# A change to a kernel

A Trainium2 kernel in Tile. Each change is traced through the code before it is run; then its result is given, and at the end why.

## The inputs

From the reference program:

~~~python
D_MODEL = 2048
BATCH = 1
SEQ = 256
DEPTH = 2
N_HEADS = 16
HEAD_DIM = 128
N_KV_HEADS = 4
Q_GROUP = N_HEADS // N_KV_HEADS
ATT_WIDTH = N_HEADS * HEAD_DIM
KV_WIDTH = N_KV_HEADS * HEAD_DIM
MOBA_BLOCK = 256
MOBA_TOPK = 3
Q_CHUNK = 128
SWA_WINDOW = 128
SWA_BLOCK = 128
NUM_BUCKETS = 32
MAX_DISTANCE = 128
D_FF = 5504
CONV_WIDTH = 3
N_A_LAYERS = DEPTH // 2
N_B_LAYERS = DEPTH - N_A_LAYERS
ALPHA = (2.0 * DEPTH) ** 0.25
BETA = (8.0 * DEPTH) ** -0.25
LN_EPS = 1e-5
NEG = -1e30
kernel_name = "yoco_moba_swa_convffn_deepnorm"
_drawn_inputs = setup_inputs
def setup_inputs(seed: int = 0) -> dict:
    key = jax.random.key(seed)
    ks = jax.random.split(key, 16)
    f32 = jnp.float32
    nrm = lambda k, shape, s: jax.random.normal(k, shape, f32) * s
    x = nrm(ks[0], (BATCH, SEQ, D_MODEL), 1.0)
    rel_bias = nrm(ks[1], (NUM_BUCKETS, N_HEADS), 0.5)
    qkv_scale = jnp.concatenate([jnp.ones((2 * ATT_WIDTH,), f32), jnp.full((ATT_WIDTH,), BETA, f32)])
    moba_w_qkv = nrm(ks[2], (N_A_LAYERS, D_MODEL, 3 * ATT_WIDTH), D_MODEL ** -0.5) * qkv_scale
    moba_w_o = nrm(ks[3], (N_A_LAYERS, ATT_WIDTH, D_MODEL), BETA * ATT_WIDTH ** -0.5)
    kv_scale = jnp.concatenate([jnp.ones((KV_WIDTH,), f32), jnp.full((KV_WIDTH,), BETA, f32)])
    swa_w_kv = nrm(ks[4], (D_MODEL, 2 * KV_WIDTH), D_MODEL ** -0.5) * kv_scale
    swa_w_q = nrm(ks[5], (N_B_LAYERS, D_MODEL, ATT_WIDTH), D_MODEL ** -0.5)
    swa_sinks = nrm(ks[6], (N_B_LAYERS, N_HEADS), 1.0)
    swa_w_o = nrm(ks[7], (N_B_LAYERS, ATT_WIDTH, D_MODEL), BETA * ATT_WIDTH ** -0.5)
    ffn_w_up = nrm(ks[8], (DEPTH, D_MODEL, 2 * D_FF), D_MODEL ** -0.5)
    ffn_conv_w = nrm(ks[9], (DEPTH, CONV_WIDTH, 2 * D_FF), CONV_WIDTH ** -0.5)
    ffn_conv_b = nrm(ks[10], (DEPTH, 2 * D_FF), 0.01)
    ffn_w_down = nrm(ks[11], (DEPTH, D_FF, D_MODEL), BETA * D_FF ** -0.5)
    ln_g = 1.0 + nrm(ks[12], (DEPTH, 2, D_MODEL), 0.02)
    ln_b = nrm(ks[13], (DEPTH, 2, D_MODEL), 0.02)
    return {"x": x, "rel_bias": rel_bias, "moba_w_qkv": moba_w_qkv, "moba_w_o": moba_w_o,
            "swa_w_kv": swa_w_kv, "swa_w_q": swa_w_q, "swa_sinks": swa_sinks, "swa_w_o": swa_w_o,
            "ffn_w_up": ffn_w_up, "ffn_conv_w": ffn_conv_w, "ffn_conv_b": ffn_conv_b,
            "ffn_w_down": ffn_w_down, "ln_g": ln_g, "ln_b": ln_b}
def setup_inputs(seed=0):
    import zlib
    import numpy as np
    out = dict(_drawn_inputs(seed))
    spreads = {}
    factors = {'swa_sinks': 25.728, 'ffn_conv_b': 8.0, 'rel_bias': 2.822, 'swa_w_q': 2.747}
    for name, (base, spread) in spreads.items():
        noise = np.random.default_rng([zlib.crc32(name.encode()), seed]).standard_normal(out[name].shape)
        drawn = base * np.exp(spread * noise) if base else spread * noise
        out[name] = __import__('jax').numpy.asarray(drawn.astype(out[name].dtype))
    for name, factor in factors.items():
        out[name] = (out[name] * factor).astype(out[name].dtype)
    return out
~~~

## The kernel

This version passes the check below.

~~~python
import math
from contextlib import ExitStack
import numpy as np
import concourse.bass as bass
import concourse.tile as tile
from concourse import mybir
from concourse.masks import make_identity
from concourse._compat import with_exitstack
F32 = mybir.dt.float32
F32R = mybir.dt.float32r
AF = mybir.ActivationFunctionType
ALU = mybir.AluOpType
AX = mybir.AxisListType
P = 128
T = 256
D = 2048
KB = D // P
NH = 16
KVH = 4
GRP = NH // KVH
DFF = 5504
FT = DFF // P
NCH = D // 512
NBUCKET = 32
MAXD = 128
WINDOW = 128
ALPHA = math.sqrt(2.0)
EPS = 1e-5
NEG = -1e30
SCALE = P ** -0.5
UL = 384
RAW_BUFS = 4
HALF_BUFS = 4
AHEAD = HALF_BUFS - 1
HW = 1024
@with_exitstack
def trunk(ctx: ExitStack, tc: tile.TileContext, wst, xT_in, x_in, relb, onehot, umask, sinks, conv, ln_g, ln_b, out):
    nc = tc.nc
    ctx.enter_context(tc.manual_schedule())
    const = ctx.enter_context(tc.tile_pool(name="const", bufs=1))
    wpool = ctx.enter_context(tc.tile_pool(name="wpool", bufs=RAW_BUFS))
    spool = ctx.enter_context(tc.tile_pool(name="spool", bufs=HALF_BUFS))
    psum = ctx.enter_context(tc.tile_pool(name="psum", bufs=4, space=bass.MemoryType.PSUM))
    dram = ctx.enter_context(tc.tile_pool(name="dram", bufs=1, space=bass.MemoryType.DRAM))
    stat = ctx.enter_context(tc.tile_pool(name="stat", bufs=4))
    gbp = ctx.enter_context(tc.tile_pool(name="gbp", bufs=1))
    n_halves = wst.shape[0]
    raws, halves = {}, {}
    todo = {"load": 0, "split": 0}
    def load_weights():
        u = todo["load"]
        if u < n_halves:
            raws[u] = wpool.tile([P, HW], F32, name="raw")
            nc.sync.dma_start(raws[u], wst[u])
            todo["load"] += 1
    def split_upto(i):
        while todo["split"] <= min(i, n_halves - 1):
            s = todo["split"]
            r = raws.pop(s)
            wh = spool.tile([P, HW], F32R, name="wh")
            wl = spool.tile([P, HW], F32R, name="wl")
            nc.scalar.activation(wh, r, AF.Copy)
            nc.vector.tensor_tensor(out=wl, in0=r, in1=wh.bitcast(F32), op=ALU.subtract)
            halves[s] = (wh, wl)
            todo["split"] += 1
            load_weights()
    slot = {"now": 0}
    agenda = {}
    def at(s, f, *a):
        agenda.setdefault(max(s, slot["now"]), []).append((f, a))
    def step():
        for f, a in agenda.pop(slot["now"], []):
            f(*a)
        slot["now"] += 1
    def flush():
        while agenda:
            step()
    nexth = {"i": 0}
    def take(ahead=AHEAD):
        i = nexth["i"]
        nexth["i"] += 1
        split_upto(i + ahead)
        return halves.pop(i)
    xT = const.tile([P, KB, 2 * T], F32R, name="xT")
    res = const.tile([P, 2, D], F32, name="res")
    with tc.tile_pool(name="x0", bufs=1) as x0p:
        xc = x0p.tile([P, KB, T], F32, name="xc")
        for k0, k1 in ((0, 2), (2, 4), (4, 8), (8, 12), (12, 16)):
            nc.sync.dma_start(xc[:, k0:k1], xT_in[:, k0:k1, :])
            if todo["load"] < RAW_BUFS:
                load_weights()
            nc.scalar.activation(xT[:, k0:k1, 0:T], xc[:, k0:k1], AF.Copy)
            nc.vector.tensor_tensor(out=xT[:, k0:k1, T:2 * T], in0=xc[:, k0:k1],
                                    in1=xT[:, k0:k1, 0:T].bitcast(F32), op=ALU.subtract)
            if k0 < 8:
                split_upto(todo["split"])
    def load_residual():
        for t in range(2):
            nc.gpsimd.dma_start(res[:, t, :], x_in[t * P:(t + 1) * P, :])
    at(24, load_residual)
    ident = const.tile([P, P], F32, name="ident")
    make_identity(nc, ident)
    eps = const.tile([P, 1], F32, name="eps")
    nc.vector.memset(eps, EPS)
    sk = const.tile([P, NH], F32, name="sk")
    nc.gpsimd.dma_start(sk, bass.AP(tensor=sinks.tensor, offset=sinks.offset, ap=[[0, P], [1, NH]]))
    nsk = const.tile([P, NH], F32, name="nsk")
    nc.vector.tensor_scalar(nsk, sk, -1.0, None, op0=ALU.mult)
    junk = const.tile([P, 1], F32, name="junk")
    ud = dram.tile([2, NH, UL], F32, name="ud")
    band = dram.tile([2, NH, P, 2 * P], F32, name="band")
    with tc.tile_pool(name="up", bufs=1) as up:
        rb = up.tile([NBUCKET, NH], F32, name="rb")
        nc.gpsimd.dma_start(rb, relb)
        oh = up.tile([NBUCKET, UL], F32, name="oh")
        nc.gpsimd.dma_start(oh, onehot)
        um = up.tile([NH, 2, UL], F32, name="um")
        nc.gpsimd.dma_start(um, umask)
        pu = psum.tile([P, 512], F32, name="at")
        nc.tensor.matmul(pu[:NH, :UL], rb, oh, start=True, stop=True)
        us = up.tile([NH, 2, UL], F32, name="us")
        for l in range(2):
            nc.vector.tensor_tensor(out=us[:, l], in0=pu[:NH, :UL], in1=um[:, l], op=ALU.add)
            nc.gpsimd.dma_start(ud[l], us[:, l])
    def spread_bias(l, h0, h1):
        a = ud[l, h0:h1, :]
        nc.gpsimd.dma_start(band[l, h0:h1], bass.AP(tensor=a.tensor, offset=a.offset + P - 1,
                                                    ap=[[UL, h1 - h0], [-1, P], [1, 2 * P]]))
    def load_bias(bias, l, h0, h1):
        nc.gpsimd.dma_start(bias[:, h0:h1, :], band[l, h0:h1].rearrange("h q j -> q h j"))
    def ws_unit(acc, ordered=True):
        def cols(w, j):
            return w[:, j * P:(j + 1) * P]
        o = acc[:, 0:T]
        if not ordered:
            pair = [take(AHEAD - i) for i in range(2)]
            for k in range(KB):
                wh, wl = pair[k // 8]
                nc.tensor.matmul(o, cols(wh, k % 8), xT[:, k, 0:T], start=(k == 0), stop=False)
                nc.tensor.matmul(o, cols(wl, k % 8), xT[:, k, 0:T], start=False, stop=False)
            for k in range(KB):
                nc.tensor.matmul(o, cols(pair[k // 8][0], k % 8), xT[:, k, T:2 * T], start=False, stop=(k == KB - 1))
            for i in range(2):
                step()
            return
        for hf in range(2):
            wh, wl = take()
            for j in range(8):
                k = hf * 8 + j
                nc.tensor.matmul(acc, cols(wh, j), xT[:, k, :], start=(k == 0), stop=False)
                nc.tensor.matmul(o, cols(wl, j), xT[:, k, 0:T], start=False, stop=(k == KB - 1))
            step()
    class Moving:
        def __init__(self, src, nk):
            self.src, self.nk, self.half, self.pos = src, nk, None, 0
        def block(self, ahead=AHEAD):
            if self.pos % 2 == 0:
                self.half = take(ahead)
            j = self.pos % 2
            self.pos += 1
            return [w[:, j * 512:(j + 1) * 512] for w in self.half]
        def mm(self, acc, k, t, wh, wl):
            sh = self.src[:, k, t * P:(t + 1) * P]
            sl = self.src[:, k, T + t * P:T + (t + 1) * P]
            nc.tensor.matmul(acc, sh, wh, start=(k == 0), stop=False)
            nc.tensor.matmul(acc, sh, wl, start=False, stop=False)
            nc.tensor.matmul(acc, sl, wh, start=False, stop=(k == self.nk - 1))
        def tilewise(self, accs, k, n, done):
            blocks = [self.block(AHEAD - i // 2) for i in range(n)]
            for t in range(2):
                for i, (wh, wl) in enumerate(blocks):
                    self.mm(accs[t], k + i, t, wh, wl)
                    if t and i % 2:
                        split_upto(nexth["i"] + i // 2)
                        step()
                done(t)
        def chunk(self, accs, early=None, late=None):
            k = 0
            if early:
                k = 2 * HALF_BUFS
                self.tilewise(accs, 0, k, early)
            last = min(2 * HALF_BUFS, self.nk) if late else 0
            if last:
                last -= (self.pos + self.nk - k - last) % 2
            while k < self.nk - last:
                wh, wl = self.block()
                for t in range(2):
                    self.mm(accs[t], k, t, wh, wl)
                k += 1
                if self.pos % 2 == 0:
                    step()
            if late:
                self.tilewise(accs, k, last, late)
    def acc_tile():
        return psum.tile([P, 512], F32, name="acc")
    def project_out(src, nk, li, after, preload):
        mv = Moving(src, nk)
        stats = stat.tile([P, 2, NCH, 6], F32, name="stats", bufs=1)
        gb = gbp.tile([P, 2, D], F32, name="gb")
        for i, a in enumerate((ln_g, ln_b)):
            nc.gpsimd.dma_start(gb[:, i], bass.AP(tensor=a.tensor, offset=a.offset + li * D, ap=[[0, P], [1, D]]))
        ag, rs = {}, {}
        def evac(n, t, acc):
            z = res[:, t, n * 512:(n + 1) * 512]
            nc.vector.scalar_tensor_tensor(z, z, ALPHA, acc, op0=ALU.mult, op1=ALU.add)
            nc.vector.bn_stats(stats[:, t, n, :], z)
        def moments(t):
            ag[t] = stat.tile([P, 2], F32, name="ag")
            nc.vector.bn_aggr(ag[t], stats[:, t, :, :])
            sd = stat.tile([P, 1], F32, name="sd")
            nc.scalar.activation(sd, ag[t][:, 1:2], AF.Sqrt, bias=eps, scale=1.0)
            if t:
                nc.scalar.activation(junk, eps, preload)
            rs[t] = stat.tile([P, 1], F32, name="rs")
            return sd
        def norm(t, c):
            cs = slice(c * 512, (c + 1) * 512)
            z = res[:, t, cs]
            nc.vector.scalar_tensor_tensor(z, z, ag[t][:, 0:1], gb[:, 0, cs], op0=ALU.subtract, op1=ALU.mult)
            nc.vector.scalar_tensor_tensor(z, z, rs[t], gb[:, 1, cs], op0=ALU.mult, op1=ALU.add)
            if not after:
                nc.sync.dma_start(out[t * P:(t + 1) * P, cs], z)
        def turn(t, c):
            pt = psum.tile([P, 512], F32, name="at")
            for j in range(4):
                k = 4 * c + j
                nc.tensor.transpose(pt[:, j * P:(j + 1) * P], res[:, t, k * P:(k + 1) * P], ident)
            nc.scalar.activation(xT[:, 4 * c:4 * c + 4, t * P:(t + 1) * P],
                                 pt.rearrange("p (a b) -> p a b", a=4), AF.Copy)
            return pt
        def low(t, c, pt):
            nc.vector.tensor_tensor(out=xT[:, 4 * c:4 * c + 4, T + t * P:T + (t + 1) * P],
                                    in0=pt.rearrange("p (a b) -> p a b", a=4),
                                    in1=xT[:, 4 * c:4 * c + 4, t * P:(t + 1) * P].bitcast(F32), op=ALU.subtract)
        def late(t):
            evac(NCH - 1, t, accs[t])
            if t == 0 or not after:
                sd = moments(t)
                nc.vector.reciprocal(rs[t], sd)
                for c in range(NCH):
                    norm(t, c)
                return
            pts = [turn(0, c) for c in range(2)]
            sd = moments(1)
            for c in range(2):
                low(0, c, pts[c])
            nc.vector.reciprocal(rs[1], sd)
            pts += [turn(0, c) for c in range(2, NCH)]
            norm(1, 0)
            low(0, 2, pts[2])
            norm(1, 1)
            low(0, 3, pts[3])
            norm(1, 2)
            norm(1, 3)
        for n in range(NCH):
            accs = [acc_tile(), acc_tile()]
            if n < NCH - 1:
                mv.chunk(accs)
                for t in range(2):
                    evac(n, t, accs[t])
            else:
                nc.scalar.activation(junk, eps, AF.Sqrt)
                mv.chunk(accs, late=late)
        def rest():
            pts = [turn(1, c) for c in range(NCH)]
            for c in range(NCH):
                low(1, c, pts[c])
        return rest
    def attention(pool, l, h, qk, vt, kT, bias, oT, s0):
        S = {}
        def scores():
            ps = psum.tile([P, 512], F32, name="at")
            nc.tensor.matmul(ps[:, 0:P], qk[:, 0:P], kT[:, 0:P], start=True, stop=True)
            nc.tensor.matmul(ps[:, P:3 * P], qk[:, P:2 * P], kT[:, 0:2 * P], start=True, stop=True)
            L = pool.tile([P, 3 * P], F32, name="L", bufs=3)
            nc.vector.scalar_tensor_tensor(L[:, 0:P], ps[:, 0:P], SCALE, bias[:, h, P:2 * P], op0=ALU.mult, op1=ALU.add)
            nc.vector.scalar_tensor_tensor(L[:, P:3 * P], ps[:, P:3 * P], SCALE, bias[:, h, :], op0=ALU.mult, op1=ALU.add)
            nm = stat.tile([P, 2], F32, name="nm")
            nc.vector.reduce_max(nm[:, 0:1], L[:, 0:P], axis=AX.X, negate=True)
            nc.vector.reduce_max(nm[:, 1:2], L[:, P:3 * P], axis=AX.X, negate=True)
            if l:
                nc.vector.tensor_scalar(nm, nm, nsk[:, h:h + 1], None, op0=ALU.min)
            sm = stat.tile([P, 2], F32, name="sm")
            nc.scalar.activation(L[:, 0:P], L[:, 0:P], AF.Exp, bias=nm[:, 0:1], scale=1.0, accum_out=sm[:, 0:1])
            nc.scalar.activation(L[:, P:3 * P], L[:, P:3 * P], AF.Exp, bias=nm[:, 1:2], scale=1.0, accum_out=sm[:, 1:2])
            if l:
                es = stat.tile([P, 2], F32, name="es")
                nc.scalar.activation(es, nm, AF.Exp, bias=sk[:, h:h + 1], scale=1.0)
                nc.vector.tensor_tensor(out=sm, in0=sm, in1=es, op=ALU.add)
            rs = stat.tile([P, 2], F32, name="rsm")
            nc.vector.reciprocal(rs, sm)
            nc.vector.tensor_scalar(L[:, 0:P], L[:, 0:P], rs[:, 0:1], None, op0=ALU.mult)
            nc.vector.tensor_scalar(L[:, P:3 * P], L[:, P:3 * P], rs[:, 1:2], None, op0=ALU.mult)
            S["L"] = L
        def transposes():
            pt = psum.tile([P, 512], F32, name="at")
            for j in range(3):
                nc.tensor.transpose(pt[:, j * P:(j + 1) * P], S["L"][:, j * P:(j + 1) * P], ident)
            PT = pool.tile([P, 3 * P], F32, name="PT", bufs=3)
            nc.scalar.activation(PT, pt[:, 0:3 * P], AF.Copy)
            S["PT"] = PT
        def values():
            po = psum.tile([P, 512], F32, name="at")
            PT = S["PT"]
            nc.tensor.matmul(po[:, 0:T], vt[:, 0, :], PT[:, 0:T], start=True, stop=False)
            nc.tensor.matmul(po[:, P:T], vt[:, 1, :], PT[:, T:T + P], start=False, stop=True)
            nc.scalar.activation(oT[:, h, 0:T], po[:, 0:T], AF.Copy)
            nc.vector.tensor_tensor(out=oT[:, h, T:2 * T], in0=po[:, 0:T], in1=oT[:, h, 0:T].bitcast(F32),
                                    op=ALU.subtract)
        at(s0 + 1, scores)
        at(s0 + 3, transposes)
        at(s0 + 4, values)
    def layer_attention(l, rest):
        with tc.tile_pool(name=f"att{l}", bufs=2) as pool:
            bias = pool.tile([P, NH, 2 * P], F32, name="bias", bufs=1)
            for i, h in enumerate(range(0, NH, 4)):
                at(slot["now"] + (8 - 4 * l) * i, spread_bias, l, h, h + 4)
                at(slot["now"] + (8 - 4 * l) * i, load_bias, bias, l, h, h + 4)
            oT = pool.tile([P, NH, 2 * T], F32R, name="oT", bufs=1)
            def v_group(early=None):
                mv = Moving(xT, KB)
                accs = [acc_tile(), acc_tile()]
                mv.chunk(accs, early=early)
                vt = pool.tile([P, 2, 512], F32, name="vt", bufs=1 if l else 2)
                for t in range(2):
                    nc.scalar.activation(vt[:, t, :], accs[t], AF.Copy)
                return vt
            def feat_unit(name, bufs):
                acc = acc_tile()
                ws_unit(acc)
                o = pool.tile([P, T], F32, name=name, bufs=bufs)
                nc.scalar.activation(o, acc[:, T:2 * T], AF.Copy)
                nc.vector.tensor_tensor(out=o, in0=acc[:, 0:T], in1=o, op=ALU.add)
                return o
            if l == 0:
                for g in range(NH // 4):
                    vt = v_group()
                    for j in range(4):
                        h = 4 * g + j
                        q = feat_unit("qT", 4)
                        k = feat_unit("kT", 4)
                        attention(pool, l, h, q, vt[:, :, j * P:(j + 1) * P], k, bias, oT, slot["now"])
            else:
                vt = v_group(lambda t: rest() if t == 0 else None)
                ks = [feat_unit("kT", KVH) for _ in range(KVH)]
                for h in range(NH):
                    q = feat_unit("qT", 4)
                    j = h // GRP
                    attention(pool, l, h, q, vt[:, :, j * P:(j + 1) * P], ks[j], bias, oT, slot["now"])
            return project_out(oT, NH, 2 * l, True, AF.Gelu_apprx_tanh)
    def layer_ffn(l, rest):
        with tc.tile_pool(name=f"ffn{l}", bufs=2) as pool:
            aT = pool.tile([P, FT, 2 * T], F32R, name="aT", bufs=1)
            cw = pool.tile([P, FT, 2, 4], F32, name="cw", bufs=1)
            nc.gpsimd.dma_start(cw, conv[l])
            rest()
            for i in range(FT):
                a = []
                for s in range(2):
                    first = i == 0 and s == 0
                    acc = acc_tile()
                    ws_unit(acc, not first)
                    w = cw[:, i, s, :]
                    h = acc[:, 0:T]
                    if not first:
                        h = pool.tile([P, T], F32, name="h")
                        nc.scalar.activation(h, acc[:, T:2 * T], AF.Copy)
                        nc.vector.tensor_tensor(out=h, in0=acc[:, 0:T], in1=h, op=ALU.add)
                    c = pool.tile([P, T], F32, name=f"c{s}")
                    nc.scalar.activation(c, h, AF.Identity, bias=w[:, 3:4], scale=w[:, 2:3])
                    nc.vector.scalar_tensor_tensor(c[:, 1:T], h[:, 0:T - 1], w[:, 1:2], c[:, 1:T], op0=ALU.mult, op1=ALU.add)
                    nc.vector.scalar_tensor_tensor(c[:, 2:T], h[:, 0:T - 2], w[:, 0:1], c[:, 2:T], op0=ALU.mult, op1=ALU.add)
                    if s == 0:
                        nc.scalar.activation(c, c, AF.Gelu_apprx_tanh)
                    a.append(c)
                nc.vector.tensor_tensor(out=a[0], in0=a[0], in1=a[1], op=ALU.mult)
                nc.scalar.activation(aT[:, i, 0:T], a[0], AF.Copy)
                nc.vector.tensor_tensor(out=aT[:, i, T:2 * T], in0=a[0], in1=aT[:, i, 0:T].bitcast(F32), op=ALU.subtract)
            return project_out(aT, FT, 2 * l + 1, l == 0, AF.Exp)
    rest = None
    for l in range(2):
        rest = layer_ffn(l, layer_attention(l, rest))
    flush()
def _bucket(d):
    n = np.maximum(d, 0)
    me = NBUCKET // 2
    nf = np.maximum(n, 1).astype(np.float32)
    large = me + (np.log(nf / np.float32(me)) / np.float32(math.log(MAXD / me)) * np.float32(NBUCKET - me)).astype(np.int32)
    return np.where(n < me, n, np.minimum(large, NBUCKET - 1))
def _consts():
    d = 2 * P - 1 - np.arange(UL)
    onehot = (_bucket(d)[None, :] == np.arange(NBUCKET)[:, None]).astype(np.float32)
    m0 = np.where(d >= 0, 0.0, NEG).astype(np.float32)
    m1 = np.where((d >= 0) & (d < WINDOW), 0.0, NEG).astype(np.float32)
    return onehot, np.broadcast_to(np.stack([m0, m1]), (NH, 2, UL)).copy()
def _still(w):
    k, n = w.shape
    return w.reshape(2, k // P // 2, P, n // P, P).transpose(3, 0, 2, 1, 4).reshape(n // P, 2, P, HW)
def _moving(w):
    k, n = w.shape
    b = w.reshape(k // P, P, n // 512, 512).transpose(2, 0, 1, 3).reshape(-1, 2, P, 512)
    return b.transpose(0, 2, 1, 3).reshape(-1, P, HW)
def _stream(w_qkv, w_o0, w_kv, w_q, w_o1, w_up, w_down):
    parts = []
    q, k, v = (w_qkv[:, i * D:(i + 1) * D] for i in range(3))
    for g in range(4):
        c = slice(512 * g, 512 * (g + 1))
        parts.append(_moving(v[:, c]))
        parts.append(np.stack([_still(q[:, c]), _still(k[:, c])], 1).reshape(-1, P, HW))
    def ffn(l):
        up = w_up[l]
        parts.append(np.stack([_still(up[:, :DFF]), _still(up[:, DFF:])], 1).reshape(-1, P, HW))
        parts.append(_moving(w_down[l]))
    parts.append(_moving(w_o0))
    ffn(0)
    parts.append(_moving(w_kv[:, 512:]))
    parts.append(_still(w_kv[:, :512]).reshape(-1, P, HW))
    parts.append(_still(w_q).reshape(-1, P, HW))
    parts.append(_moving(w_o1))
    ffn(1)
    return np.concatenate(parts, 0)
def kernel(**inputs):
    import concourse.bacc as _bacc
    from concourse.bass_utils import run_bass_kernel_spmd as _run
    a = {k: np.asarray(v) for k, v in inputs.items()}
    x = a["x"].reshape(T, D)
    onehot, umask = _consts()
    cv = np.concatenate([a["ffn_conv_w"], a["ffn_conv_b"][:, None, :]], 1)
    cv = cv.reshape(2, 4, 2, FT, P).transpose(0, 4, 3, 2, 1)
    host = {
        "wst": _stream(a["moba_w_qkv"][0], a["moba_w_o"][0], a["swa_w_kv"], a["swa_w_q"][0], a["swa_w_o"][0],
                       a["ffn_w_up"], a["ffn_w_down"]),
        "xT": x.reshape(T, KB, P).transpose(2, 1, 0),
        "x": x,
        "rel_bias": a["rel_bias"],
        "onehot": onehot,
        "umask": umask,
        "sinks": a["swa_sinks"],
        "conv": cv,
        "ln_g": a["ln_g"].reshape(4, D),
        "ln_b": a["ln_b"].reshape(4, D),
    }
    nc = _bacc.Bacc("TRN2", target_bir_lowering=False, num_devices=1)
    arrays, ap = {}, {}
    for name, v in host.items():
        v = np.ascontiguousarray(v)
        arrays[f"in_{name}_dram"] = v
        ap[name] = nc.dram_tensor(f"in_{name}_dram", v.shape, mybir.dt.from_np(v.dtype), kind="ExternalInput").ap()
    o = nc.dram_tensor("out_0_dram", (T, D), F32, kind="ExternalOutput").ap()
    with tile.TileContext(nc) as tc:
        trunk(tc, ap["wst"], ap["xT"], ap["x"], ap["rel_bias"], ap["onehot"], ap["umask"], ap["sinks"], ap["conv"],
              ap["ln_g"], ap["ln_b"], o)
    r = _run(nc, [arrays], core_ids=[0])
    return r.results[0]["out_0_dram"].reshape(1, T, D)
~~~

## The check

Each version is built for the chip and then run in the instruction-level simulator with its race detector on. The run must end, and the outputs must be finite and agree with the reference within bounds. A version can fail by a data race, a semaphore race, a deadlock, NaN or inf, wrong values, a read of memory that it has not written, or a refusal by the build. The simulator fills memory that was never written with NaN and refuses most reads of bytes that still belong to an earlier tile. Tile gives a tile its slot at its first write; tiles of one tag take their slots in the order in which the code first writes them, while other ready work may be reordered; a deadlock over slots is found when the kernel is built.

## Change 1, to the kernel above

~~~diff
--- before.py
+++ after.py
@@ -34,7 +34,7 @@
 AHEAD = HALF_BUFS - 1
 HW = 1024
 @with_exitstack
-def trunk(ctx: ExitStack, tc: tile.TileContext, wst, xT_in, x_in, relb, onehot, umask, sinks, conv, ln_g, ln_b, out):
+def trunk(ctx: ExitStack, tc: tile.TileContext, wst, xT_in, x_in, relb, onehot, umask, sinks, conv_in, ln_g, ln_b, out):
     nc = tc.nc
     ctx.enter_context(tc.manual_schedule())
     const = ctx.enter_context(tc.tile_pool(name="const", bufs=1))
@@ -65,21 +65,23 @@
             todo["split"] += 1
             load_weights()
     slot = {"now": 0}
-    agenda = {}
-    def at(s, f, *a):
-        agenda.setdefault(max(s, slot["now"]), []).append((f, a))
-    def step():
+    before, behind = {}, {}
+    def at(n, f, *a):
+        before.setdefault(slot["now"] + n, []).append((f, a))
+    def pe_at(n, f, *a):
+        behind.setdefault(slot["now"] + n, []).append((f, a))
+    def run(agenda):
         for f, a in agenda.pop(slot["now"], []):
             f(*a)
+    def step():
+        run(behind)
         slot["now"] += 1
-    def flush():
-        while agenda:
-            step()
     nexth = {"i": 0}
     def take(ahead=AHEAD):
         i = nexth["i"]
         nexth["i"] += 1
         split_upto(i + ahead)
+        run(before)
         return halves.pop(i)
     xT = const.tile([P, KB, 2 * T], F32R, name="xT")
     res = const.tile([P, 2, D], F32, name="res")
@@ -140,8 +142,11 @@
                 nc.tensor.matmul(o, cols(wl, k % 8), xT[:, k, 0:T], start=False, stop=False)
             for k in range(KB):
                 nc.tensor.matmul(o, cols(pair[k // 8][0], k % 8), xT[:, k, T:2 * T], start=False, stop=(k == KB - 1))
-            for i in range(2):
-                step()
+            step()
+            split_upto(nexth["i"])
+            run(before)
+            step()
+            split_upto(nexth["i"] + 1)
             return
         for hf in range(2):
             wh, wl = take()
@@ -171,8 +176,9 @@
                 for i, (wh, wl) in enumerate(blocks):
                     self.mm(accs[t], k + i, t, wh, wl)
                     if t and i % 2:
+                        step()
                         split_upto(nexth["i"] + i // 2)
-                        step()
+                        run(before)
                 done(t)
         def chunk(self, accs, early=None, late=None):
             k = 0
@@ -257,7 +263,7 @@
             if n < NCH - 1:
                 mv.chunk(accs)
                 for t in range(2):
-                    evac(n, t, accs[t])
+                    at(0, evac, n, t, accs[t])
             else:
                 nc.scalar.activation(junk, eps, AF.Sqrt)
                 mv.chunk(accs, late=late)
@@ -266,71 +272,83 @@
             for c in range(NCH):
                 low(1, c, pts[c])
         return rest
-    def attention(pool, l, h, qk, vt, kT, bias, oT, s0):
+    def attention(pool, l, h, qT, vt, kT, bias, oT):
+        at_tile = lambda: psum.tile([P, 512], F32, name="at")
+        L = pool.tile([P, 3 * P], F32, name="L", bufs=3)
+        PT = pool.tile([P, 3 * P], F32, name="PT", bufs=3)
+        nm = stat.tile([P, 2], F32, name="nm")
         S = {}
+        tiles = ((0, slice(0, P)), (1, slice(P, 3 * P)))
         def scores():
-            ps = psum.tile([P, 512], F32, name="at")
-            nc.tensor.matmul(ps[:, 0:P], qk[:, 0:P], kT[:, 0:P], start=True, stop=True)
-            nc.tensor.matmul(ps[:, P:3 * P], qk[:, P:2 * P], kT[:, 0:2 * P], start=True, stop=True)
-            L = pool.tile([P, 3 * P], F32, name="L", bufs=3)
-            nc.vector.scalar_tensor_tensor(L[:, 0:P], ps[:, 0:P], SCALE, bias[:, h, P:2 * P], op0=ALU.mult, op1=ALU.add)
-            nc.vector.scalar_tensor_tensor(L[:, P:3 * P], ps[:, P:3 * P], SCALE, bias[:, h, :], op0=ALU.mult, op1=ALU.add)
-            nm = stat.tile([P, 2], F32, name="nm")
-            nc.vector.reduce_max(nm[:, 0:1], L[:, 0:P], axis=AX.X, negate=True)
-            nc.vector.reduce_max(nm[:, 1:2], L[:, P:3 * P], axis=AX.X, negate=True)
+            S["ps"] = ps = at_tile()
+            nc.tensor.matmul(ps[:, 0:P], qT[:, 0:P], kT[:, 0:P], start=True, stop=True)
+            nc.tensor.matmul(ps[:, P:3 * P], qT[:, P:T], kT[:, 0:T], start=True, stop=True)
+        def logits():
+            for t, c in tiles:
+                nc.vector.scalar_tensor_tensor(L[:, c], S["ps"][:, c], SCALE, bias[:, h, (1 - t) * P:2 * P],
+                                               op0=ALU.mult, op1=ALU.add)
+                nc.vector.reduce_max(nm[:, t:t + 1], L[:, c], axis=AX.X, negate=True)
             if l:
                 nc.vector.tensor_scalar(nm, nm, nsk[:, h:h + 1], None, op0=ALU.min)
+        def softmax():
             sm = stat.tile([P, 2], F32, name="sm")
-            nc.scalar.activation(L[:, 0:P], L[:, 0:P], AF.Exp, bias=nm[:, 0:1], scale=1.0, accum_out=sm[:, 0:1])
-            nc.scalar.activation(L[:, P:3 * P], L[:, P:3 * P], AF.Exp, bias=nm[:, 1:2], scale=1.0, accum_out=sm[:, 1:2])
+            for t, c in tiles:
+                nc.scalar.activation(L[:, c], L[:, c], AF.Exp, bias=nm[:, t:t + 1], scale=1.0, accum_out=sm[:, t:t + 1])
             if l:
                 es = stat.tile([P, 2], F32, name="es")
                 nc.scalar.activation(es, nm, AF.Exp, bias=sk[:, h:h + 1], scale=1.0)
                 nc.vector.tensor_tensor(out=sm, in0=sm, in1=es, op=ALU.add)
             rs = stat.tile([P, 2], F32, name="rsm")
             nc.vector.reciprocal(rs, sm)
-            nc.vector.tensor_scalar(L[:, 0:P], L[:, 0:P], rs[:, 0:1], None, op0=ALU.mult)
-            nc.vector.tensor_scalar(L[:, P:3 * P], L[:, P:3 * P], rs[:, 1:2], None, op0=ALU.mult)
-            S["L"] = L
+            for t, c in tiles:
+                nc.vector.tensor_scalar(L[:, c], L[:, c], rs[:, t:t + 1], None, op0=ALU.mult)
         def transposes():
-            pt = psum.tile([P, 512], F32, name="at")
+            S["pt"] = pt = at_tile()
             for j in range(3):
-                nc.tensor.transpose(pt[:, j * P:(j + 1) * P], S["L"][:, j * P:(j + 1) * P], ident)
-            PT = pool.tile([P, 3 * P], F32, name="PT", bufs=3)
-            nc.scalar.activation(PT, pt[:, 0:3 * P], AF.Copy)
-            S["PT"] = PT
+                nc.tensor.transpose(pt[:, j * P:(j + 1) * P], L[:, j * P:(j + 1) * P], ident)
+        def probabilities():
+            nc.scalar.activation(PT, S["pt"][:, 0:3 * P], AF.Copy)
         def values():
-            po = psum.tile([P, 512], F32, name="at")
-            PT = S["PT"]
+            S["po"] = po = at_tile()
             nc.tensor.matmul(po[:, 0:T], vt[:, 0, :], PT[:, 0:T], start=True, stop=False)
             nc.tensor.matmul(po[:, P:T], vt[:, 1, :], PT[:, T:T + P], start=False, stop=True)
+        def outputs():
+            po = S["po"]
             nc.scalar.activation(oT[:, h, 0:T], po[:, 0:T], AF.Copy)
             nc.vector.tensor_tensor(out=oT[:, h, T:2 * T], in0=po[:, 0:T], in1=oT[:, h, 0:T].bitcast(F32),
                                     op=ALU.subtract)
-        at(s0 + 1, scores)
-        at(s0 + 3, transposes)
-        at(s0 + 4, values)
+        pe_at(0, scores)
+        at(1, logits)
+        at(2, softmax)
+        pe_at(2, transposes)
+        at(3, probabilities)
+        pe_at(3, values)
+        at(4, outputs)
     def layer_attention(l, rest):
         with tc.tile_pool(name=f"att{l}", bufs=2) as pool:
             bias = pool.tile([P, NH, 2 * P], F32, name="bias", bufs=1)
             for i, h in enumerate(range(0, NH, 4)):
-                at(slot["now"] + (8 - 4 * l) * i, spread_bias, l, h, h + 4)
-                at(slot["now"] + (8 - 4 * l) * i, load_bias, bias, l, h, h + 4)
+                at((8 - 4 * l) * i, spread_bias, l, h, h + 4)
+                at((8 - 4 * l) * i, load_bias, bias, l, h, h + 4)
             oT = pool.tile([P, NH, 2 * T], F32R, name="oT", bufs=1)
             def v_group(early=None):
                 mv = Moving(xT, KB)
                 accs = [acc_tile(), acc_tile()]
                 mv.chunk(accs, early=early)
                 vt = pool.tile([P, 2, 512], F32, name="vt", bufs=1 if l else 2)
-                for t in range(2):
-                    nc.scalar.activation(vt[:, t, :], accs[t], AF.Copy)
+                def evac():
+                    for t in range(2):
+                        nc.scalar.activation(vt[:, t, :], accs[t], AF.Copy)
+                at(0, evac)
                 return vt
             def feat_unit(name, bufs):
                 acc = acc_tile()
                 ws_unit(acc)
                 o = pool.tile([P, T], F32, name=name, bufs=bufs)
-                nc.scalar.activation(o, acc[:, T:2 * T], AF.Copy)
-                nc.vector.tensor_tensor(out=o, in0=acc[:, 0:T], in1=o, op=ALU.add)
+                def evac():
+                    nc.scalar.activation(o, acc[:, T:2 * T], AF.Copy)
+                    nc.vector.tensor_tensor(out=o, in0=acc[:, 0:T], in1=o, op=ALU.add)
+                at(0, evac)
                 return o
             if l == 0:
                 for g in range(NH // 4):
@@ -339,48 +357,51 @@
                         h = 4 * g + j
                         q = feat_unit("qT", 4)
                         k = feat_unit("kT", 4)
-                        attention(pool, l, h, q, vt[:, :, j * P:(j + 1) * P], k, bias, oT, slot["now"])
+                        attention(pool, l, h, q, vt[:, :, j * P:(j + 1) * P], k, bias, oT)
             else:
                 vt = v_group(lambda t: rest() if t == 0 else None)
                 ks = [feat_unit("kT", KVH) for _ in range(KVH)]
                 for h in range(NH):
                     q = feat_unit("qT", 4)
                     j = h // GRP
-                    attention(pool, l, h, q, vt[:, :, j * P:(j + 1) * P], ks[j], bias, oT, slot["now"])
+                    attention(pool, l, h, q, vt[:, :, j * P:(j + 1) * P], ks[j], bias, oT)
             return project_out(oT, NH, 2 * l, True, AF.Gelu_apprx_tanh)
     def layer_ffn(l, rest):
         with tc.tile_pool(name=f"ffn{l}", bufs=2) as pool:
             aT = pool.tile([P, FT, 2 * T], F32R, name="aT", bufs=1)
             cw = pool.tile([P, FT, 2, 4], F32, name="cw", bufs=1)
-            nc.gpsimd.dma_start(cw, conv[l])
+            nc.gpsimd.dma_start(cw, conv_in[l])
             rest()
+            def conv(i, s, acc, whole, c):
+                w = cw[:, i, s, :]
+                h = acc[:, 0:T]
+                if not whole:
+                    h = pool.tile([P, T], F32, name="h")
+                    nc.scalar.activation(h, acc[:, T:2 * T], AF.Copy)
+                    nc.vector.tensor_tensor(out=h, in0=acc[:, 0:T], in1=h, op=ALU.add)
+                nc.vector.tensor_scalar(c, h, w[:, 2:3], w[:, 3:4], op0=ALU.mult, op1=ALU.add)
+                nc.vector.scalar_tensor_tensor(c[:, 1:T], h[:, 0:T - 1], w[:, 1:2], c[:, 1:T], op0=ALU.mult, op1=ALU.add)
+                nc.vector.scalar_tensor_tensor(c[:, 2:T], h[:, 0:T - 2], w[:, 0:1], c[:, 2:T], op0=ALU.mult, op1=ALU.add)
+            def gate(i, g, v):
+                nc.vector.tensor_tensor(out=g, in0=g, in1=v, op=ALU.mult)
+            def store(i, g):
+                nc.scalar.activation(aT[:, i, 0:T], g, AF.Copy)
+                nc.vector.tensor_tensor(out=aT[:, i, T:2 * T], in0=g, in1=aT[:, i, 0:T].bitcast(F32), op=ALU.subtract)
             for i in range(FT):
-                a = []
-                for s in range(2):
+                g, v = (pool.tile([P, T], F32, name=f"c{s}") for s in range(2))
+                for s, c in enumerate((g, v)):
                     first = i == 0 and s == 0
                     acc = acc_tile()
                     ws_unit(acc, not first)
-                    w = cw[:, i, s, :]
-                    h = acc[:, 0:T]
-                    if not first:
-                        h = pool.tile([P, T], F32, name="h")
-                        nc.scalar.activation(h, acc[:, T:2 * T], AF.Copy)
-                        nc.vector.tensor_tensor(out=h, in0=acc[:, 0:T], in1=h, op=ALU.add)
-                    c = pool.tile([P, T], F32, name=f"c{s}")
-                    nc.scalar.activation(c, h, AF.Identity, bias=w[:, 3:4], scale=w[:, 2:3])
-                    nc.vector.scalar_tensor_tensor(c[:, 1:T], h[:, 0:T - 1], w[:, 1:2], c[:, 1:T], op0=ALU.mult, op1=ALU.add)
-                    nc.vector.scalar_tensor_tensor(c[:, 2:T], h[:, 0:T - 2], w[:, 0:1], c[:, 2:T], op0=ALU.mult, op1=ALU.add)
+                    at(0, conv, i, s, acc, first, c)
                     if s == 0:
-                        nc.scalar.activation(c, c, AF.Gelu_apprx_tanh)
-                    a.append(c)
-                nc.vector.tensor_tensor(out=a[0], in0=a[0], in1=a[1], op=ALU.mult)
-                nc.scalar.activation(aT[:, i, 0:T], a[0], AF.Copy)
-                nc.vector.tensor_tensor(out=aT[:, i, T:2 * T], in0=a[0], in1=aT[:, i, 0:T].bitcast(F32), op=ALU.subtract)
+                        at(1, nc.scalar.activation, c, c, AF.Gelu_apprx_tanh)
+                at(0, gate, i, g, v)
+                at(1, store, i, g)
             return project_out(aT, FT, 2 * l + 1, l == 0, AF.Exp)
     rest = None
     for l in range(2):
         rest = layer_ffn(l, layer_attention(l, rest))
-    flush()
 def _bucket(d):
     n = np.maximum(d, 0)
     me = NBUCKET // 2
~~~

### Trace

1. Hunks, in order.
- `trunk` signature: `conv` becomes `conv_in`; only a name.
- Scheduler: one `agenda` with absolute slots becomes `before` (run inside `take`, after `split_upto`) and `behind` (run inside `step`). `at(n, ...)` is now relative. `flush` is gone.
- `ws_unit` unordered branch and `tilewise`: `step`, `split_upto` and `run(before)` are reordered.
- `project_out`: `evac` for n < 3 becomes `at(0, evac, n, t, accs[t])`; touches tag `acc`, `res`, `stats`.
- `attention`: split into seven closures; tags `L`, `PT`, `nm`, `sm`, `es`, `rsm`, PSUM tag `at`.
- `layer_attention`: bias offsets are relative; evacuations of `vt`, `qT`, `kT` are deferred.
- `layer_ffn`: `conv`, Gelu, `gate`, `store` deferred; tags `h`, `c0`, `c1`; the tap-2 ACTIVATE becomes a `tensor_scalar`.
- The final `flush()` is removed.

2. Rule of the new scheduler. `run(agenda)` does `agenda.pop(slot["now"], [])`, so it serves only the present slot. An entry in `before[s]` executes only if `run(before)` is called after registration while `now` is still s. The old `step` ran its list at the end of the slot, so an entry for the present slot always ran. The question for every `at(0, ...)` is therefore whether a `take` follows before the next `step`.

3. Start. `at(24, load_residual)` is registered at `now` = 0, so the key is 24 as before. Attention 0 uses 8 slots for a `v_group` and 2 for each `feat_unit`; each slot has one `take`, so slot 24 is served. The residual is first used by `evac` in `project_out`, far beyond slot 24. This closes on `run(before)` in `take`.

4. Bias, layer 0: keys 0, 8, 16, 24. The first head registers after 8 + 2 + 2 = 12 slots, and its `logits` run at 13, after heads 0..3 were loaded at 0. Heads 4..7 are loaded at 8, heads 8..11 at 16, heads 12..15 at 24. Group 1 ends its `v_group` at slot 32. All loads come before their reads in program order.

5. Attention, head 0, `now` = 12. `q` evacuates in `before[10]`, `k` in `before[12]`; `scores` is in `behind[12]`, run by `step` after that slot's `take`. Is `ps` written before `logits` reads it? `logits` is in `before[13]`, so yes. `softmax` is 14 before, `transposes` 14 behind, `probabilities` 15 before, `values` 15 behind, `outputs` 16 before. `vt` is evacuated at slot 8's `take`. Every reader follows its writer. `L` and `PT` have three slots with heads four slots apart; the shortest spacing, two slots in layer 1, still leaves at most two heads overlapping.

6. Do the last heads finish before `project_out` reads `oT`? With `now` = s at head 15, `outputs` run at s + 4; `chunk` with nk = 16 uses k = 14, 15 in slot s + 7. In layer 1, head 14 ends at s + 2 and head 13 at s. The removal of `flush` leaves nothing of attention behind.

7. `project_out` of attention, nk = 16. After n = 0, `pos` is 16, which is even, so `chunk` ends with `step()`. `at(0, evac, ...)` lands in a fresh slot. Block 16 of n = 1 meets `self.pos % 2 == 0`, calls `take`, and both `evac` entries run. The same holds at `pos` 32 and 48. For n = 3, `last` = 8, then 48 + 16 - 0 - 8 = 56 is even, so 8 remains. `late` performs the last `evac` directly. The four `bn_stats` chunks per t are all written, so this path is sound.

8. FFN units. `conv` for s = 0 runs at slot a, Gelu at a + 1, `conv` for s = 1 and then `gate` at a + 2, `store` at a + 3. After i = 42 these reach the first slots of `project_out`, and k = 42 of `aT` is read about 21 slots later. `c0` and `c1` have two slots and are written in turn. The `tensor_scalar` takes two [P, 1] fp32 pointers of one dtype, which the Trainium skill's VectorE page allows. For the first unit, `h` is a PSUM slice and the sole tensor input there; the later `scalar_tensor_tensor` has one PSUM and one SBUF input, within the PSUM page's limit of one PSUM input. The unordered unit's second slot has its own `run(before)`.

9. FFN `project_out`, nk = FT = 5504 / 128 = 43, which is odd. In n = 0, takes occur at `pos` 0, 2, ..., 42. Block 42 runs `take` in slot s, which pops `before[s]`, and leaves `pos` = 43. `if self.pos % 2 == 0` is false, so no `step` follows. The loop leaves `chunk` and registers both `evac(0, t)` in `before[s]`. Does anything run `before[s]` again? In n = 1 the first `block` sees `pos` = 43, so `take` is skipped and the second column half of `self.half` is used. `pos` becomes 44, and `step()` runs `behind` only and increments `now` to s + 1. The next `take` pops `before[s + 1]`. The two `evac(0, t)` entries are never executed.

10. The other boundaries. After n = 1, `pos` = 86 is even, `step` has run, and n = 2 opens with a `take`: `evac(1, t)` runs. After n = 2, `pos` = 129 is odd, and n = 3 opens with no `take` and then a `step` at 130: `evac(2, t)` is lost. Its `late` size: 129 + 43 - 8 = 164, even, so `last` = 8 and the plain loop runs 35 blocks first. Chunks 0 and 2 are thus lost for both t.

11. Consequence. `stats` is a new tile per `project_out`, tag `stats`, `bufs=1`, written only by `bn_stats` in `evac`. In FFN 0, `late(0)` runs `evac(3, 0, ...)` and then `moments(0)`, whose `nc.vector.bn_aggr(ag[t], stats[:, t, :, :])` reads all four chunks. Chunks 0 and 2 of this tile have no writer; their bytes hold attention 0's statistics, whose tile had the same single slot. This is a read of bytes still belonging to an earlier tile, which the simulator refuses.

12. Could a slot deadlock come before it? The unread `acc` tiles of chunks 0 and 2 have only matmuls as accessors, and a release depends on a tile's accessors, so their banks free when those matmuls end. No cycle forms, and space is unchanged in kind.

13. Ranking. The lost `evac` is certain on every schedule, since it is fixed while the Python code traces. Were stale bytes readable, the result would be wrong values, because chunks 0 and 2 would also lack the FFN addition; the refused read of `stats` comes earlier. The forecast is a stop at `bn_aggr` of the first FFN projection.

Verdict before the run: it reads memory that it has not written, or goes out of bounds (chance of passing: 2 in 100).

### Result

The version read memory that it had not written, or went out of bounds.

~~~text
RuntimeError: Attempt to read data for sbuf tensor stats_8076 (id: 1227) accessed memory that's potentially conflicting with
  - stats_2703 (line 204, id: 433)
~~~

## Trying a fix

Steps 9, 10 and 11 found this fault: `stats_8076` (id 1227) is likely the first FFN projection's tile, and `stats_2703` (line 204, id 433) the earlier attention projection's. After an odd `mv.pos`, the repair must register `evac` one slot later, when a `take` will serve it.

~~~diff
--- before.py
+++ after.py
@@ -264,5 +264,5 @@
                 mv.chunk(accs)
                 for t in range(2):
-                    at(0, evac, n, t, accs[t])
+                    at(mv.pos % 2, evac, n, t, accs[t])
             else:
                 nc.scalar.activation(junk, eps, AF.Sqrt)
~~~

At `pos` 43 and 129 the entries go to the slot opened by the next block's `step`, and the following `take` runs them; even positions keep offset 0. All four `stats` chunks are then written before `bn_aggr`. At most four `acc` tiles are live, matching `bufs=4`, and no space is added. The remaining risk is a later fault in the deferred FFN or layer 1 work that the early stop hid. Chance of passing: 90 in 100.

The patched version passed the check.

The run confirms that every `stats` chunk is written before `bn_aggr` reads it; the patched version was not run on a chip. The patch cures the fault: at `pos` 43 and 129 both `evac` entries now execute, and they stay deferred, so nothing of the change is given up. "the repair must register `evac` one slot later" is too strong: a `run(before)` before `project_out` leaves the slot would also serve.

## Why change 1 failed

The cause is a lost callback. The code's own scheduler sets the deciding rule: `run` serves only the key equal to `slot["now"]`, and `step()` advances the slot without running `before`, so an entry filed under the present slot after that slot's last `run(before)` is never popped. The kernel before the change called `evac` directly, whatever the parity of `pos`.

A chip's output would be wrong too (inferred from the code, not run): two of four column chunks miss their scaling and projection, and their statistics are stale.

The trace in hindsight. Step 9 decided it and holds: the odd 43 blocks leave `pos` at 43. Recounted, these hold too: takes at `pos` 0 to 42, `pos` 86 after chunk 1, 129 after chunk 2, 129 + 43 - 8 = 164, and 35 plain blocks. Step 11 named the tile pair in kind; that the printed names belong to FFN 0 and attention 0 is likely. The result settles step 12's doubt, since the build ended and the simulator reached the read. Steps 3 to 8 agree with the patched version's pass: its `run` still serves only the present slot. The pass alone does not show in which slot each entry ran; recounted in the code, the slots hold.

To carry over. When direct calls become entries keyed to a scheduler's slots, check for every registration that the list is run after it while the entry's own slot is the present one, above all where an odd trip count (43 blocks, two per slot) ends mid-slot.
